# A change to a kernel

A Trainium2 kernel in raw Bass. Each change is traced through the code before it is run; then its result is given, and at the end why.

## The inputs

From the reference program:

~~~python
D_MODEL = 1024
BATCH = 1
SEQ = 256
DEPTH = 4
N_MIXERS = 3
N_A = (DEPTH + 2) // 3
N_B = (DEPTH + 1) // 3
N_C = DEPTH // 3
EPS = 1e-6
GM_CHUNK = 128
GM_GROUPS = 8
GM_INNER = 2 * D_MODEL
GM_GROUP_DIM = GM_INNER // GM_GROUPS
MLA_HEADS = 8
MLA_Q_RANK = D_MODEL // 4
MLA_KV_RANK = D_MODEL // 8
MLA_NOPE = 128
MLA_ROPE = 64
MLA_V = 128
ROPE_THETA = 10000.0
ATTN_BLOCK = 128
HG_HEADS = 8
HG_DK = 128
HG_DV = D_MODEL // HG_HEADS
HG_CHUNK = 64
FF_DIM = 2816
CONV_W = 3
DEPTH_2 = 2
D_MIX = D_MODEL
GROUP_DIM = 64
W_A = D_MIX // 4
W_SSD = D_MIX // 2
W_CONF = D_MIX - W_A - W_SSD
A_CONV = 3
SSD_HEAD_DIM = 64
SSD_HEADS = W_SSD // SSD_HEAD_DIM
SSD_GROUPS = 2
SSD_STATE = 128
SSD_CONV = 4
SSD_CHUNK = 128
SSD_XBC = W_SSD + 2 * SSD_GROUPS * SSD_STATE
CONF_KERNEL = 31
IN_COLS = 3 * W_A + W_SSD + SSD_XBC + SSD_HEADS + 2 * W_CONF
D_FF = ((8 * D_MODEL // 3 + 127) // 128) * 128
N_EXPERTS = 8
TOP_K = 2
D_FF_EXPERT = 7 * D_MODEL // 2
MOE_BLOCK = 128
EPS_2 = 1e-5
def setup_inputs(seed=0):
    out = dict(first_inputs(seed))
    for name, value in second_inputs(seed + 1).items():
        if name != "x":
            out[name + "_2"] = value
    return out
def setup_inputs(seed=0):
    import zlib
    import numpy as np
    out = dict(_drawn_inputs(seed))
    spreads = {}
    factors = {'conf_ln_g_2': 3.507,
     'conf_ln_b_2': 4.223,
     'norm_final_2': 8.125,
     'mla_q_norm_g': 3.006,
     'ssd_norm_w_2': 3.172,
     'norm_ffn_2': 2.934}
    for name, (base, spread) in spreads.items():
        noise = np.random.default_rng([zlib.crc32(name.encode()), seed]).standard_normal(out[name].shape)
        drawn = base * np.exp(spread * noise) if base else spread * noise
        out[name] = __import__('jax').numpy.asarray(drawn.astype(out[name].dtype))
    for name, factor in factors.items():
        out[name] = (out[name] * factor).astype(out[name].dtype)
    return out
~~~

## The kernel

This version passes the check below. Parts that the changes do not touch are left out, as marked.

~~~python
from contextlib import ExitStack
import concourse.bass as bass
from concourse import mybir
import numpy as np
F32 = mybir.dt.float32
I32 = mybir.dt.int32
ALU = mybir.AluOpType
ACT = mybir.ActivationFunctionType
AX_X = mybir.AxisListType.X
P = 128
TOK = 256
D = 1024
KD = D // P
DEPTH, DEPTH_2 = 4, 2
EPS, EPS_2 = 1e-6, 1e-5
FF = 2816
KF = FF // P
GM_INNER, GM_GROUPS = 2048, 8
KG = GM_INNER // P
HEADS = 8
Q_RANK, KV_RANK, NOPE, ROPE = 256, 128, 128, 64
ATT_SCALE = float((NOPE + ROPE) ** -0.5)
ROPE_THETA = 10000.0
W_A, W_SSD, W_CONF = 256, 512, 256
SSD_HEADS, SSD_GROUPS = 8, 2
CONF_KERNEL = 31
EXPERTS, EF = 8, 3584
KE = EF // P
SLOTS = P
PASSES = EXPERTS + (2 * TOK) // (SLOTS + 1)
LEVELS = [128, 64, 32, 16, 8, 4, 2, 1]
NEG = -1e30
RING = 4
SLAB_TILES = 16
ADA_SLABS = DEPTH * 6 * D // 256
ADA_ACT = 6
SLABS = {
# ... lines 38 to 64 left out
STAGES = [("ada", 0), ("gmlp", 0), ("ffn", 0), ("mla", 1), ("ffn", 1), ("hgrn", 2), ("ffn", 2),
# ... lines 66 to 81 left out
COL, NCOL = column_layout()
CONST = {"mask": 0, "ident": 8 * P, "tri": 9 * P, "neg": 10 * P, "ones": 11 * P, "sel": 13 * P,
         "iota": 21 * P, "prior": 22 * P, "expert": 22 * P + 8}
NCONST = 22 * P + 16
class Count:
    def __init__(self, sem):
        self.sem = sem
        self.seen = {}
        self.made = 0
    def tick(self):
        self.made += 1
        return self.sem
    def own(self, eng):
        eng.wait_ge(self.sem, self.made)
    def wait(self, eng, n=1):
        self.seen[eng] = self.seen.get(eng, 0) + n
        eng.wait_ge(self.sem, self.seen[eng])
    def now(self, eng):
        return self.seen.get(eng, 0)
    def skip(self, eng, n):
        self.seen[eng] = self.seen.get(eng, 0) + n
def build(nc, ins, out, stages=STAGES):
# ... lines 104 to 108 left out
    with ExitStack() as ctx:
        def sb(name, shape, dt=F32):
            return ctx.enter_context(nc.sbuf_tensor(name, shape, dt))
        def sem(name):
            return ctx.enter_context(nc.semaphore(name))
        ring = sb("ring", [P, RING, SLAB_TILES * P])
        X = sb("X", [P, KD, TOK])
        H = sb("H", [P, KD, TOK])
        T = sb("T", [P, KD, TOK])
        C = sb("C", [P, 4, 2, TOK])
        A = sb("A", [P, 32, TOK])
        B = sb("B", [P, 64, TOK])
        R = sb("R", [P, 2, TOK])
        MU = sb("MU", [P, TOK])
# ... lines 123 to 137 left out
        ps = [ctx.enter_context(nc.psum_tensor(f"ps{i}", [P, 512], F32)) for i in range(8)]
# ... lines 139 to 143 left out
        def V(name, i=0, n=1):
            return vec[:, COL[name] + i:COL[name] + i + n]
        def sel(h):
            return con[:, CONST["sel"] + h * P:CONST["sel"] + (h + 1) * P]
# ... lines 148 to 154 left out
        free_act = sem("free_act")
# ... lines 156 to 158 left out
        act_done = Count(sem("act_done"))
        act_pe = Count(sem("act_pe"))
        dve_act = Count(sem("dve_act"))
# ... lines 162 to 176 left out
        CREDIT = 4
        freed = {"act": CREDIT, "dve": CREDIT}
        def norm_of(kind, i):
            if kind == "final_1":
                return 0, None, X, COL["final_g"], None, None
            if kind == "final_2":
                return 1, None, H, COL["norm_final_2"], None, None
            if kind in ("hybrid", "swiglu", "moe"):
                return 1, None, H, COL["norm_mix_2" if kind == "hybrid" else "norm_ffn_2"] + i * KD, None, None
            m = i * 48 + (24 if kind == "ffn" else 0)
            return 0, m, H, COL["ffn_g" if kind == "ffn" else "mix_g"] + i * KD, m + KD, m + 2 * KD
        def run(do):
            for kind, i in stages:
                if kind != "ada":
                    do["norm"](norm_of(kind, i))
                if not kind.startswith("final"):
                    do[kind](i)
# ... lines 194 to 198 left out
        SPP = nu + nd
        EV_PE, EV_ACT, EV_ADD = 6, 4, 4
        h_total = KD * sum(norm_of(kind, i)[2] is H for kind, i in stages if kind != "ada")
        block = ctx.enter_context(nc.Block())
        def bank_uses(name):
            n = SLABS[name][0]
            who = {"gm_in": "act", "mla_a": "act", "mla_qb": "act", "mla_kvb": "act", "hg_in": "act",
                   "hy_in": "act"}.get(name, "dve")
            banks = {"ada": 0, "gm_out": 4, "ff_down": 4, "sw_down": 4, "moe_down": 4, "mla_qb": 12,
                     "mla_kvb": 8}.get(name, n)
            return banks, who
        before, total = {}, dict(freed)
# ... lines 211 to 272 left out
        def _(pe):
            mm = nc.tensor.matmul
            def slab_wait(g, r=0):
                pe.wait_ge(w_ready[g % RING], r * 16 + 16 * (g // RING + 1))
            def banks_back(sec):
                pe.wait_ge(free_act, before[sec]["act"])
                pe.wait_ge(free_dve, before[sec]["dve"])
            def bank_wait(sec, m, r=0):
                _, who = bank_uses(sec[0])
                pe.wait_ge({"act": free_act, "dve": free_dve}[who], r + (before[sec][who] + m - 3))
            def pair(bank, slot, src, n=TOK):
                for j in range(2):
                    for k in range(KD):
                        last = mm(bank[:, j * n:(j + 1) * n], ring[:, slot, k * 256 + j * P:k * 256 + j * P + P],
                                  src[:, k, :], start=(k == 0), stop=(k == KD - 1))
                return last
# ... lines 289 to 305 left out
            def deep_body(sec, src, i, kt, per_tile, r0):
# ... lines 307 to 309 left out
                for m in range(2):
                    pe.wait_ge(free_dve, i * 2 + r0[0] + (before[sec]["dve"] + m - 1))
                    for j in range(2):
                        for part in range(per_tile):
# ... lines 314 to 322 left out
            def gemm_deep(sec, src, kt, per_tile):
                banks_back(sec)
                with pe.Fori(0, 2) as i:
                    deep_body(sec, src, i, kt, per_tile, (0, 0))
            def stat(dst, tiles):
                for k, t in enumerate(tiles):
                    last = mm(dst, ones, t, start=(k == 0), stop=(k == len(tiles) - 1))
                return last
            def norm(_):
                for k in range(KD):
                    if k % 2 == 0:
                        dve_pe.wait(pe)
                    last = mm(ps[4][:, 0:TOK], ones, T[:, k, :], start=(k == 0), stop=(k == KD - 1))
                last.then_inc(pe_done.sem, 1)
            def ada(_):
                with pe.Fori(0, ADA_SLABS // 4) as i:
                    for b in range(4):
                        pe.wait_ge(ada_sum, i * 4 + (b + 1))
                        for j in range(2):
                            last = mm(ps[4][:, bass.ds(i * 8 + (2 * b + j), 1)], C[:, b, 0, j * P:(j + 1) * P],
                                      ones[:, 0:1], start=True, stop=True)
                        last.then_inc(slab_done, 1)
                pe.wait_ge(in_ready, 48)
            def gmlp(i):
                j = i // 3
                h_ready.wait(pe, KD)
                gemm(("gm_in", j), H)
                pe.wait_ge(free_act, before[("gm_out", j)]["act"])
                stat(ps[4][:, 0:TOK], [A[:, KG + k, :] for k in range(KG)]).then_inc(pe_done.sem, 1)
                dve_pe.wait(pe)
                stat(ps[4][:, 256:512], [B[:, k, :] for k in range(KG)]).then_inc(pe_done.sem, 1)
                for q in range(KG // 2):
                    act_pe.wait(pe)
                    if q >= 2:
                        act_pe.wait(pe)
                    for k in range(2):
                        for c in range(2):
                            last = nc.tensor.transpose(ps[4 + q % 2][:, (2 * k + c) * P:(2 * k + c + 1) * P],
                                                       A[:, KG + 2 * q + k, c * P:(c + 1) * P], ident)
                    last.then_inc(pe_done.sem, 1)
                act_pe.wait(pe, 2)
                for q in range(KG // 2):
                    if q >= 2:
# ... lines 366 to 374 left out
            def ffn(i):
                h_ready.wait(pe, KD)
                gemm(("ff_up", i), H)
                g_ready.wait(pe, KF)
                gemm_deep(("ff_down", i), A, KF, 2)
            def swiglu(_):
                h_ready.wait(pe, KD)
                gemm(("sw_up", 0), H)
                pe.wait_ge(free_dve, before[("sw_down", 0)]["dve"])
                gemm_deep(("sw_down", 0), A, KF, 2)
            def mla(i):
# ... lines 386 to 408 left out
                for b in range(4):
                    bank_wait(sec, b)
                    for j in range(2):
                        o = (2 * b + j) * P
                        last = mm(ps[b][:, j * TOK:(j + 1) * TOK], ring[:, g % RING, o:o + P], A[:, 2, :],
                                  start=True, stop=True)
                    last.then_inc(pe_done.sem, 1)
                for b in range(4):
                    bank_wait(sec, 4 + b)
                    t, half = b // 2, b % 2
                    last = mm(ps[b][:, :], A[:, 2, t * P:(t + 1) * P],
                              ring[:, g % RING, 1024 + half * 512:1024 + half * 512 + 512], start=True, stop=True)
                    last.then_inc(slab_done if b == 3 else pe_done.sem, 1)
                pe.wait_ge(free_act, before[("mla_o", 0)]["act"])
                dve_pe.wait(pe)
                def scores(h):
                    for q, (lo, hi) in enumerate([(0, P), (P, 384)]):
                        n = hi - lo
                        mm(ps[h % 2][:, lo:hi], B[:, 8 + h, q * P:(q + 1) * P], A[:, 8 + h, 0:n],
                           start=True, stop=False)
                        last = mm(ps[h % 2][:, lo:hi], B[:, 16 + h, q * P:(q + 1) * P], A[:, 3, 0:n],
                                  start=False, stop=True)
                    last.then_inc(pe_done.sem, 1)
                scores(0)
                for h in range(HEADS):
# ... lines 434 to 440 left out
                    last.then_inc(pe_done.sem, 1)
                    act_pe.wait(pe, 2 if h else 1)
                    pt = T[:, 4 + 2 * (h % 2):6 + 2 * (h % 2), :].rearrange("p a t -> p (a t)")
                    v = B[:, 32:40, :].rearrange("p (t a) c -> p t (a c)", t=2)
                    mm(ps[4 + h % 2][:, 0:TOK], v[:, 0, h * P:(h + 1) * P], pt[:, 0:256], start=True, stop=False)
                    mm(ps[4 + h % 2][:, P:TOK], v[:, 1, h * P:(h + 1) * P], pt[:, 256:384], start=False, stop=True)\
                        .then_inc(pe_done.sem, 1)
                act_pe.wait(pe)
                gemm(("mla_o", 0), B[:, 40:48, :])
            def hgrn(i):
# ... lines 451 to 463 left out
                for n, L in enumerate(LEVELS + [0]):
# ... lines 465 to 468 left out
                    for h in range(HEADS):
                        q, k = (B[:, 32 + h, :], B[:, 40 + h, :]) if L else (A[:, h, :], B[:, h, :])
                        if L == 128:
                            last = mm(ps[4 + h // 4][:, (h % 4) * P:(h % 4 + 1) * P], k[:, 0:P], q[:, P:TOK],
                                      start=True, stop=True)
                        else:
                            for t in range(2):
                                o = (h % 2) * TOK + t * P
                                last = mm(ps[4 + h // 2][:, o:o + P], k[:, t * P:(t + 1) * P],
                                          q[:, t * P:(t + 1) * P], start=True, stop=True)
                    last.then_inc(pe_done.sem, 1)
                dve_pe.wait(pe, 2)
                pe.wait_ge(free_act, before[("hg_in", 0)]["act"] + 16)
                iv = A[:, 24:32, :].rearrange("p (t a) c -> p t (a c)", t=2)
                att = B[:, 48:60, :].rearrange("p a c -> p (a c)").rearrange("p (h c) -> p h c", h=HEADS)
                for h in range(HEADS):
                    o = (h % 2) * TOK
                    mm(ps[h // 2][:, o:o + TOK], iv[:, 0, h * P:(h + 1) * P], att[:, h, 0:TOK],
                       start=True, stop=False)
                    last = mm(ps[h // 2][:, o + P:o + TOK], iv[:, 1, h * P:(h + 1) * P], att[:, h, TOK:384],
                              start=False, stop=True)
                    if h % 2:
                        last.then_inc(pe_done.sem, 1)
                dve_pe.wait(pe)
                for b in range(4):
                    last = mm(ps[4 + b][:, :], ones, B[:, 8 + 2 * b:10 + 2 * b, :], start=True, stop=True)
                last.then_inc(pe_done.sem, 1)
                dve_pe.wait(pe)
                gemm(("hg_o", 0), B[:, 32:40, :])
            def hybrid(i):
                h_ready.wait(pe, KD)
                gemm(("hy_in", i), H)
                dve_pe.wait(pe)
                for n in range(4):
                    last = nc.tensor.transpose(ps[4][:, n * P:(n + 1) * P],
                                               B[:, 20 + n // 2, (n % 2) * P:(n % 2 + 1) * P], ident)
                last.then_inc(pe_done.sem, 1)
                act_pe.wait(pe)
                for t in range(2):
                    for n in range(4):
                        last = nc.tensor.transpose(ps[5 + t][:, n * P:(n + 1) * P],
                                                   B[:, 12 + n, t * P:(t + 1) * P], ident)
                last.then_inc(pe_done.sem, 1)
                pe.wait_ge(free_act, before[("hy_out", i)]["act"])
                for g in range(SSD_GROUPS):
                    dst = ps[2 + g]
                    mm(dst[:, 0:TOK], B[:, 16 + g, 0:P], B[:, 18 + g, 0:TOK], start=True, stop=True)
                    last = mm(dst[:, TOK:384], B[:, 16 + g, P:TOK], B[:, 18 + g, P:TOK], start=True, stop=True)
                last.then_inc(pe_done.sem, 1)
                def spread(h):
                    mm(ps[h % 2][:, 0:TOK], sel(h), B[:, 21, :], start=True, stop=True).then_inc(pe_done.sem, 1)
                spread(0)
                dve_pe.wait(pe)
                for h in range(SSD_HEADS):
                    if h + 1 < SSD_HEADS:
                        spread(h + 1)
                    dve_pe.wait(pe)
                    m = T[:, 4 + 2 * (h % 2):6 + 2 * (h % 2), :].rearrange("p a t -> p (a t)")
                    xd = B[:, 24 + h, :]
                    y = ps[4 + h // 2]
                    mm(y[:, 0:TOK], xd[:, 0:P], m[:, 0:TOK], start=(h % 2 == 0), stop=False)
                    last = mm(y[:, P:TOK], xd[:, P:TOK], m[:, TOK:384], start=False, stop=(h % 2 == 1))
                    if h % 2:
                        last.then_inc(pe_done.sem, 1)
                dve_pe.wait(pe)
                for g in range(SSD_GROUPS):
                    last = stat(ps[0][:, g * TOK:(g + 1) * TOK], [B[:, 48 + 2 * g + k, :] for k in range(2)])
                last.then_inc(pe_done.sem, 1)
                dve_pe.wait(pe)
                stat(ps[1][:, 0:TOK], [A[:, 2 + k, :] for k in range(2)]).then_inc(pe_done.sem, 1)
                dve_pe.wait(pe)
                stat(ps[1][:, TOK:512], [A[:, 4 + k, :] for k in range(2)]).then_inc(pe_done.sem, 1)
                act_pe.wait(pe)
                dve_pe.wait(pe)
                gemm(("hy_out", i), B[:, 56:64, :])
            def moe(_):
# ... lines 545 to 557 left out
                chosen = [passes[:, 0, t, 0:EXPERTS] for t in range(2)]
                mm(ps[6][:, 0:8], tri, chosen[0], start=True, stop=True)
                mm(ps[6][:, 8:16], ones, chosen[0], start=True, stop=False)
                mm(ps[6][:, 8:16], tri, chosen[1], start=False, stop=True)
                mm(ps[6][:, 16:24], ones, chosen[0], start=True, stop=False)
                mm(ps[6][:, 16:24], ones, chosen[1], start=False, stop=True).then_inc(pe_done.sem, 1)
                act_pe.wait(pe)
                pe.wait_ge(dve_moe, 1)
                def gather():
                    for k in range(KD):
                        for t in range(2):
                            last = mm(ps[6 + k // 4][:, (k % 4) * SLOTS:(k % 4 + 1) * SLOTS],
                                      h_tok[:, t, k * P:(k + 1) * P], place[:, t * SLOTS:(t + 1) * SLOTS],
                                      start=(t == 0), stop=(t == 1))
                    last.then_inc(pe_moe, 1)
                gather()
                up, down = ("moe_up", 0), ("moe_down", 0)
                gu, gd, f0 = first_slab[up], first_slab[down], before[up]["dve"]
                pe.wait_ge(plan_ready, 1)
                count = pe.value_load(plan_i[0:1, PASSES:PASSES + 1], min_val=EXPERTS, max_val=PASSES)
                with pe.Fori(0, count) as p:
# ... lines 579 to 606 left out
                    for m in range(4):
                        if m >= 2:
                            pe.wait_ge(dve_add, p * EV_ADD + m)
                        for j in range(2):
                            o = (2 * m + j) * P
                            last = mm(ps[6 + m % 2][:, j * TOK:(j + 1) * TOK], y_slot[:, o:o + P], gplace_t,
                                      start=True, stop=True)
                        last.then_inc(pe_moe, 1)
            pe.wait_ge(con_ready, 16)
# ... lines 616 to 618 left out
        def _(act):
            af = nc.scalar.activation
            def step(ins):
                ins.then_inc(act_step.tick(), 1)
                act_step.own(act)
            def evac(sec, func, dst, count=None, m0=0):
                g0 = first_slab[sec] + m0
                count = count or SLABS[sec[0]][0]
                rounds = count // 4
                s = 0
                if rounds > 1:
                    with act.Fori(0, rounds) as i:
                        for b in range(4):
                            act.wait_ge(slab_done, i * 4 + (g0 + b + 1))
                            af(dst(i * 4 + b), ps[b][:, :], func).then_inc(free_act, 1)
                    s = rounds * 4
                for t in range(s, count):
                    act.wait_ge(slab_done, g0 + t + 1)
                    af(dst(t), ps[t % 4][:, :], func).then_inc(free_act, 1)
            def root(dst, src, n, e=0):
                return af(dst, src, ACT.Sqrt, bias=eps[:, e:e + 1], scale=1.0 / n)
            def tiles(buf, m0=0):
                return lambda m: buf[:, bass.ds(m * 2 + m0, 2), :].rearrange("p a t -> p (a t)")
            def norm(arg):
                e, shift = arg[0], arg[1]
                pe_done.wait(act)
                root(R[:, 0, :], ps[4][:, 0:TOK], D, e).then_inc(act_done.tick(), 1)
                if shift is not None:
                    for k in range(KD):
                        dve_act.wait(act)
                        af(H[:, k, :], T[:, k, :], ACT.Identity, bias=mod[:, shift + k:shift + k + 1])\
                            .then_inc(h_ready.sem, 1)
            def ada(_):
                af(cact[:, :], V("c", 0, KD), ACT.Silu).then_inc(act_done.tick(), 1)
                act_done.own(act)
                with act.Fori(0, ADA_SLABS // 4) as i:
                    for b in range(4):
                        act.wait_ge(w_ready[b], i * 16 + 16)
                        for k in range(ADA_ACT):
                            w = ring[:, b, k * 256:(k + 1) * 256]
                            ins = af(w, w, ACT.Copy, scale=cact[:, k:k + 1])
                        ins.then_inc(ada_scaled, 1)
                act.wait_ge(con_ready, 16)
                act.wait_ge(in_ready, 48)
            def gmlp(i):
# ... lines 664 to 667 left out
                root(R[:, 0, :], ps[4][:, 256:512], GM_INNER).then_inc(act_done.tick(), 1)
                dve_act.wait(act)
                for k in range(KG):
                    ins = af(A[:, KG + k, :], A[:, KG + k, :], ACT.Identity,
                             bias=V("gm_ln_b", j * KG + k), scale=V("gm_ln_g", j * KG + k))
                    if k % 2:
                        ins.then_inc(act_pe.tick(), 1)
                        q = k // 2
                        if q >= 1:
# ... lines 677 to 679 left out
            def copy_vt(q):
                pe_done.wait(act)
                af(B[:, 16 + 2 * q:18 + 2 * q, :].rearrange("p a t -> p (a t)"), ps[4 + q % 2][:, :],
                   ACT.Copy).then_inc(act_pe.tick(), 1)
            def ffn(i):
                sec = ("ff_up", i)
                g0 = first_slab[sec]
                f0 = before[sec]["dve"]
                def one(m, b, i4):
                    act.wait_ge(slab_done, i4 + (g0 + b + 1))
                    act.wait_ge(free_dve, i4 + (f0 + b))
                    for half in range(2):
                        c = m * 8 + (COL["ff_conv"] + i * KF * 8 + half * 4)
                        ins = af(C[:, b % 4, half, :], ps[b % 4][:, half * TOK:(half + 1) * TOK], ACT.Identity,
                                 bias=vec[:, bass.ds(c + 3, 1)], scale=vec[:, bass.ds(c + 2, 1)])
                    ins.then_inc(act_conv, 1)
                    act.wait_ge(free_dve, i4 + (f0 + b + 1))
                    af(C[:, b % 4, 0, :], C[:, b % 4, 0, :], ACT.Silu).then_inc(silu_done.sem, 1)
                with act.Fori(0, KF // 4) as r:
                    for b in range(4):
# ... lines 700 to 702 left out
            def swiglu(_):
                g0 = first_slab[("sw_up", 0)]
                with act.Fori(0, KF // 4) as i:
                    for b in range(4):
                        act.wait_ge(slab_done, i * 4 + (g0 + b + 1))
                        af(C[:, b, 0, :], ps[b][:, 0:TOK], ACT.Silu).then_inc(silu_done.sem, 1)
                for m in range(KF // 4 * 4, KF):
                    act.wait_ge(slab_done, g0 + m + 1)
                    af(C[:, m % 4, 0, :], ps[m % 4][:, 0:TOK], ACT.Silu).then_inc(silu_done.sem, 1)
            def mla(_):
                dve_act.wait(act)
                af(B[:, 60, :], B[:, 60, :], ACT.Sin)
                af(B[:, 61, :], B[:, 61, :], ACT.Sin).then_inc(act_done.tick(), 1)
# ... lines 716 to 720 left out
                for m in range(12):
# ... lines 722 to 725 left out
                    af(B[:, 8 + 2 * m:10 + 2 * m, :].rearrange("p a t -> p (a t)"), ps[m % 4][:, :], ACT.Copy)\
                        .then_inc(free_act, 1)
                g = first_slab[("mla_kvb", 0)]
                for b in range(4):
                    pe_done.wait(act)
                    af(A[:, 8 + 2 * b:10 + 2 * b, :].rearrange("p a t -> p (a t)"), ps[b][:, :], ACT.Copy)\
                        .then_inc(free_act, 1)
                for b in range(4):
                    if b == 3:
# ... lines 735 to 737 left out
                    af(B[:, 32 + 2 * b:34 + 2 * b, :].rearrange("p a t -> p (a t)"), ps[b][:, :], ACT.Copy)\
                        .then_inc(free_act, 1)
                for h in range(HEADS):
                    s = T[:, 2 * (h % 2):2 * (h % 2) + 2, :].rearrange("p a t -> p (a t)")
                    dve_act.wait(act)
                    o = 8 * (h % 2)
                    af(s[:, 0:P], s[:, 0:P], ACT.Exp, bias=small[:, o + 2:o + 3], accum_out=small[:, o + 4:o + 5])
                    af(s[:, P:384], s[:, P:384], ACT.Exp, bias=small[:, o + 3:o + 4],
                       accum_out=small[:, o + 5:o + 6]).then_inc(act_done.tick(), 1)
                    if h + 1 < HEADS:
                        pe_done.skip(act, 1)
                    if h == 0:
                        pe_done.skip(act, 1)
                    pe_done.wait(act)
                    af(T[:, 4 + 2 * (h % 2):6 + 2 * (h % 2), :].rearrange("p a t -> p (a t)")[:, 0:384],
                       ps[2 + h % 2][:, 0:384], ACT.Copy).then_inc(act_pe.tick(), 1)
                    pe_done.wait(act)
                    af(B[:, 40 + h, :], ps[4 + h % 2][:, 0:TOK], ACT.Copy).then_inc(act_pe.tick(), 1)
            def hgrn(_):
                dve_act.wait(act)
                af(lbs[:, 0:4, :], lbs[:, 0:4, :], ACT.Exp).then_inc(act_done.tick(), 1)
                evac(("hg_in", 0), ACT.Copy, tiles(A), count=12)
                act.wait_ge(free_act, before[("hg_in", 0)]["act"] + 12)
                af(A[:, 8:16, :], A[:, 8:16, :], ACT.Sigmoid).then_inc(act_done.tick(), 1)
                g0 = first_slab[("hg_in", 0)] + 12
                iv = A[:, 24:32, :].rearrange("p (t a) c -> p t (a c)", t=2)
                for b in range(4):
                    act.wait_ge(slab_done, g0 + b + 1)
                    af(iv[:, :, b * TOK:(b + 1) * TOK], ps[b][:, :].rearrange("p (t c) -> p t c", t=2), ACT.Copy)\
                        .then_inc(free_act, 1)
                dve_act.wait(act)
                af(B[:, 8:16, :], B[:, 8:16, :], ACT.Ln).then_inc(act_done.tick(), 1)
                for _ in LEVELS:
                    dve_act.wait(act)
                    step(af(B[:, 24:32, :], B[:, 24:32, :], ACT.Abs))
                    af(B[:, 24:32, :], B[:, 24:32, :], ACT.Exp, scale=-1.0).then_inc(act_done.tick(), 1)
                pe_done.skip(act, len(LEVELS) + 1)
                for b in range(4):
                    pe_done.wait(act)
                    af(B[:, 2 * b:2 * b + 2, :].rearrange("p a t -> p (a t)"), ps[b][:, :], ACT.Copy)\
                        .then_inc(free_act, 1)
                af(B[:, 24:32, :], A[:, 16:24, :], ACT.Silu)
                pe_done.wait(act)
                for b in range(4):
                    ins = root(B[:, 16 + 2 * b:18 + 2 * b, :].rearrange("p a t -> p (a t)"), ps[4 + b][:, :], P)
                ins.then_inc(act_done.tick(), 1)
            def hybrid(i):
                evac(("hy_in", i), ACT.Copy, tiles(A))
                dve_act.wait(act)
                step(af(B[:, 20, :], B[:, 20, :], ACT.Exp))
                af(B[:, 20, :], B[:, 20, :], ACT.Ln, bias=ones[:, 0:1])
                af(small[:, 0:1], V("a_log", i), ACT.Exp).then_inc(act_done.tick(), 1)
                pe_done.wait(act)
                af(B[:, 22:24, :].rearrange("p a t -> p (a t)"), ps[4][:, :], ACT.Copy).then_inc(act_done.tick(), 1)
                dve_act.wait(act)
                af(B[:, 12:20, :], B[:, 4:12, :], ACT.Silu).then_inc(act_pe.tick(), 1)
                af(B[:, 40:44, :], A[:, 6:10, :], ACT.Silu)
                af(A[:, 20:22, :], A[:, 20:22, :], ACT.Sigmoid).then_inc(act_done.tick(), 1)
                pe_done.skip(act, 2)
                for h in range(SSD_HEADS):
                    dve_act.wait(act)
                    m = T[:, 4 + 2 * (h % 2):6 + 2 * (h % 2), :].rearrange("p a t -> p (a t)")[:, 0:384]
                    af(m, m, ACT.Exp).then_inc(act_done.tick(), 1)
                pe_done.skip(act, SSD_HEADS + SSD_HEADS // 2)
                pe_done.wait(act)
                root(B[:, 52:54, :].rearrange("p a t -> p (a t)"), ps[0][:, :], 256, 1).then_inc(act_done.tick(), 1)
                pe_done.skip(act, 1)
                pe_done.wait(act)
                root(R[:, 0, :], ps[1][:, TOK:512], W_CONF, 1).then_inc(act_done.tick(), 1)
                dve_act.wait(act)
                for k in range(2):
                    ins = af(B[:, 62 + k, :], A[:, 2 + k, :], ACT.Silu, bias=V("conf_ln_b", i * 2 + k),
                             scale=V("conf_ln_g", i * 2 + k))
                ins.then_inc(act_pe.tick(), 1)
            def moe(_):
                pe_done.skip(act, 1)
                dve_act.wait(act)
                af(small[:, 40:42], small[:, 38:40], ACT.Exp).then_inc(act_done.tick(), 1)
                pe_done.wait(act)
                for n in range(4):
                    ins = af(B[:, 8 + 2 * n:10 + 2 * n, :].rearrange("p a t -> p (a t)"), ps[n][:, :], ACT.Copy)
                ins.then_inc(act_pe.tick(), 1)
                def copy_gathered():
                    for n in range(2):
                        ins = af(B[:, 16 + 2 * n:18 + 2 * n, :].rearrange("p a t -> p (a t)"), ps[6 + n][:, :],
                                 ACT.Copy)
                    ins.then_inc(act_moe, 1)
                pe_done.skip(act, 1)
                act.wait_ge(pe_moe, 1)
                copy_gathered()
                g0 = first_slab[("moe_up", 0)]
                act.wait_ge(plan_ready, 1)
                count = act.value_load(plan_i[0:1, PASSES:PASSES + 1], min_val=EXPERTS, max_val=PASSES)
                with act.Fori(0, count) as p:
                    with act.Fori(0, nu // 4) as i:
                        for b in range(4):
                            act.wait_ge(slab_done, p * SPP + i * 4 + (g0 + b + 1))
                            af(C[:, b, 0, 0:SLOTS], ps[b][:, 0:SLOTS], ACT.Silu).then_inc(silu_done.sem, 1)
                    act.wait_ge(pe_moe, p * EV_PE + 2)
                    copy_gathered()
                    act.wait_ge(pe_moe, p * EV_PE + 3)
                    af(gplace_t, ps[5][:, 256:512], ACT.Copy).then_inc(act_moe, 1)
                    for n in range(2):
# ... lines 841 to 847 left out
        def _(dve):
            tt, ts, stt = nc.vector.tensor_tensor, nc.vector.tensor_scalar, nc.vector.scalar_tensor_tensor
            def step(ins):
                ins.then_inc(dve_step.tick(), 1)
                dve_step.own(dve)
            def wide(ap, n):
                return ap.rearrange("p (o t) -> p o t", o=1).to_broadcast([P, n, TOK])
            def residual(sec, per_bank, gated):
                g0 = first_slab[sec]
                for m in range(4):
# ... lines 858 to 867 left out
                    ins.then_inc(free_dve, 1)
                    dve.wait_ge(free_dve, before[sec]["dve"] + m + 1)
                    square(m)
                squared[0] = True
            squared = [False]
            def square(m):
                xs = X[:, 2 * m:2 * m + 2, :]
                tt(T[:, 2 * m:2 * m + 2, :], xs, xs, ALU.mult).then_inc(dve_pe.tick(), 1)
            def norm(arg):
                _, shift, dst, gain, scale, gate = arg
                pe_done.skip(dve, 1)
                if not squared[0]:
                    for m in range(KD // 2):
                        square(m)
                squared[0] = False
                if shift is not None:
                    stt(out=acol[:, :], in0=mod[:, scale:scale + KD], scalar=1.0, in1=vec[:, gain:gain + KD],
# ... lines 885 to 888 left out
                for k in range(KD):
# ... lines 890 to 893 left out
                    if shift is not None:
                        ins.then_inc(dve_act.tick(), 1)
                    elif dst is X:
                        if k == KD - 1:
# ... lines 898 to 916 left out
            def gmlp(i):
# ... lines 918 to 927 left out
                step(nc.vector.reciprocal(R[:, 0, :], R[:, 0, :]))
                tt(v, v, wide(R[:, 0, :], KG), ALU.mult).then_inc(dve_act.tick(), 1)
                pe_done.skip(dve, KG // 2)
                for q in range(KG // 2):
# ... lines 932 to 937 left out
                    tt(u, u, t, ALU.mult).then_inc(dve_pe.tick(), 1)
                residual(("gm_out", j), 2, True)
            def ffn(i):
                sec = ("ff_up", i)
                def one(m, b, i4):
                    dve.wait_ge(act_conv, i4 + (i * KF + b + 1))
                    for d in (1, 2):
                        for half in range(2):
                            c = m * 8 + (COL["ff_conv"] + i * KF * 8 + half * 4)
                            o = C[:, b % 4, half, d:TOK]
                            ins = stt(out=o, in0=ps[b % 4][:, half * TOK:(half + 1) * TOK - d],
# ... lines 949 to 952 left out
                    ins.then_inc(free_dve, 1)
                    dve.wait_ge(free_dve, i4 + (before[sec]["dve"] + b + 1))
                    dve.wait_ge(silu_done.sem, i4 + (silu_done.now(dve) + b + 1))
                    tt(A[:, bass.ds(m * 1, 1), :], C[:, b % 4, 0:1, :], C[:, b % 4, 1:2, :], ALU.mult)\
# ... lines 957 to 962 left out
                silu_done.skip(dve, KF)
                residual(("ff_down", i), 4, True)
            def swiglu(_):
                s0 = silu_done.now(dve)
                with dve.Fori(0, KF // 4) as i:
                    for b in range(4):
                        dve.wait_ge(silu_done.sem, i * 4 + (s0 + b + 1))
                        tt(A[:, bass.ds(i * 4 + b, 1), :].rearrange("p a t -> p (a t)"), C[:, b, 0, :],
                           ps[b][:, TOK:512], ALU.mult).then_inc(free_dve, 1)
                for m in range(KF // 4 * 4, KF):
                    dve.wait_ge(silu_done.sem, s0 + m + 1)
                    tt(A[:, m, :], C[:, m % 4, 0, :], ps[m % 4][:, TOK:512], ALU.mult).then_inc(free_dve, 1)
                silu_done.skip(dve, KF)
                residual(("sw_down", 0), 4, False)
            def mla(_):
                ang, k, s, c = B[:, 62, :], B[:, 63, :], B[:, 60, :], B[:, 61, :]
# ... lines 979 to 987 left out
                ts(c, k, float(np.pi / 2), None, ALU.add)
                ts(s, ang, V("rope_sign"), None, ALU.mult).then_inc(dve_act.tick(), 1)
                act_done.wait(dve)
                dve.wait_ge(free_act, before[("mla_a", 0)]["act"] + 3)
                tt(B[:, 0:3, :], A[:, 0:3, :], A[:, 0:3, :], ALU.mult).then_inc(dve_pe.tick(), 1)
                tt(B[:, 3, :], A[:, 3, :], c, ALU.mult)
# ... lines 994 to 1001 left out
                ins.then_inc(dve_pe.tick(), 1)
                dve.wait_ge(free_act, before[("mla_qb", 0)]["act"] + 12)
                tt(B[:, 16:24, :], B[:, 16:24, :], wide(c, 8), ALU.mult)
                step(tt(B[:, 24:32, :], B[:, 24:32, :], wide(s, 8), ALU.mult))
                tt(B[:, 16:24, :], B[:, 16:24, :], B[:, 24:32, :], ALU.add).then_inc(dve_pe.tick(), 1)
                pe_done.skip(dve, 1 + 9 + 7)
                for h in range(HEADS):
# ... lines 1009 to 1018 left out
                    step(nc.vector.tensor_reduce(small[:, o + 1:o + 2], s_[:, P:384], AX_X, ALU.max))
                    ts(small[:, o + 2:o + 4], small[:, o:o + 2], -1.0, None, ALU.mult).then_inc(dve_act.tick(), 1)
                    act_done.wait(dve)
                    step(nc.vector.reciprocal(small[:, o + 6:o + 8], small[:, o + 4:o + 6]))
# ... lines 1023 to 1026 left out
                    pe_done.skip(dve, 2)
                residual(("mla_o", 0), 1, True)
            def hgrn(_):
                lb = lbs[:, 0:4, :]
                src = vec[:, COL["hg_lb"]:COL["hg_lb"] + DEPTH * KD].rearrange("p (d k) -> p d k", d=DEPTH)
                step(tt(lbs[:, 4:6, :], src[:, 0:2, :], src[:, 2:4, :], ALU.max))
                step(tt(lbs[:, 4, :], lbs[:, 4, :], lbs[:, 5, :], ALU.max))
                tt(lb, src, lbs[:, 4:5, :].to_broadcast([P, 4, KD]), ALU.subtract).then_inc(dve_act.tick(), 1)
                act_done.wait(dve)
                step(tt(lbs[:, 4:6, :], lbs[:, 0:2, :], lbs[:, 2:4, :], ALU.add))
# ... lines 1037 to 1045 left out
                step(ins)
                ts(B[:, 0:8, :], B[:, 8:16, :], -1.0, 1.0, ALU.mult, ALU.add).then_inc(dve_act.tick(), 1)
                act_done.wait(dve)
                for k in range(KD):
# ... lines 1050 to 1073 left out
                    else:
                        ins = tt(att[:, :, 0:3:2, :], att[:, :, 0:3:2, :], t4, ALU.add)
                        if n == len(LEVELS):
                            ins.then_inc(dve_pe.tick(), 1)
                        else:
                            step(ins)
                for n, L in enumerate(LEVELS):
                    g = 8 * TOK // (2 * L)
                    bv = bc.rearrange("p (g l) -> p g l", l=2 * L)
                    if n:
                        dve_pe.own(dve)
                    tt(dd.rearrange("p (g l) -> p g l", l=2 * L), bv,
                       bv[:, :, L - 1:L].to_broadcast([P, g, 2 * L]), ALU.subtract).then_inc(dve_act.tick(), 1)
                    if n:
                        gather(n - 1)
                    act_done.wait(dve)
                    tt(B[:, 32:40, :], A[:, 0:8, :], B[:, 24:32, :], ALU.mult)
                    tt(B[:, 40:48, :], B[:, 0:8, :], B[:, 24:32, :], ALU.mult).then_inc(dve_pe.tick(), 1)
                gather(len(LEVELS) - 1)
                gather(len(LEVELS))
                dve.wait_ge(free_act, before[("hg_in", 0)]["act"] + 20)
                tt(B[:, 8:16, :], B[:, 0:8, :], B[:, 0:8, :], ALU.mult).then_inc(dve_pe.tick(), 1)
                pe_done.skip(dve, 5)
                act_done.wait(dve)
                step(nc.vector.reciprocal(B[:, 16:24, :], B[:, 16:24, :]))
                step(stt(out=B[:, 0:8, :], in0=B[:, 0:8, :], scalar=V("hg_norm"), in1=B[:, 16:24, :],
                         op0=ALU.mult, op1=ALU.mult))
                tt(B[:, 32:40, :], B[:, 0:8, :], B[:, 24:32, :], ALU.mult).then_inc(dve_pe.tick(), 1)
                residual(("hg_o", 0), 1, True)
            def causal_conv(dst, src, n, col, taps, bias):
                for k in range(n):
                    w = col(k)
                    if bias:
                        ins = ts(dst(k), src(k), vec[:, w + taps - 1:w + taps], vec[:, w + taps:w + taps + 1],
                                 ALU.mult, ALU.add)
                    else:
                        ins = ts(dst(k), src(k), vec[:, w + taps - 1:w + taps], None, ALU.mult)
                for d in range(1, taps):
                    step(ins)
                    for k in range(n):
                        c = col(k) + taps - 1 - d
                        ins = stt(out=dst(k)[:, d:TOK], in0=src(k)[:, 0:TOK - d], scalar=vec[:, c:c + 1],
                                  in1=dst(k)[:, d:TOK], op0=ALU.mult, op1=ALU.add)
                return ins
            def hybrid(i):
                dve.wait_ge(free_act, before[("hy_in", i)]["act"] + SLABS["hy_in"][0])
                step(ts(B[:, 22, :], A[:, 22, :], V("dt_bias", i), None, ALU.add))
                step(ts(B[:, 21, :], B[:, 22, :], -1.0, None, ALU.mult))
                tt(B[:, 20, :], B[:, 21, :], B[:, 22, :], ALU.min).then_inc(dve_act.tick(), 1)
                step(ts(B[:, 22, :], B[:, 22, :], 0.0, None, ALU.max))
                nc.vector.memset(B[:, 24:32, :], 0.0)
                act_done.wait(dve)
                step(tt(B[:, 20, :], B[:, 20, :], B[:, 22, :], ALU.add))
                step(ts(B[:, 23, :], B[:, 20, :], small[:, 0:1], -1.0, ALU.mult, ALU.mult))
                nc.vector.tensor_tensor_scan(B[:, 21, :], ones_wide, B[:, 23, :], 0.0, ALU.mult, ALU.add)\
                    .then_inc(dve_pe.tick(), 1)
                causal_conv(lambda k: B[:, 4 + k, :], lambda k: A[:, 10 + k, :], 8,
                            lambda k: COL["conv_ssd"] + (i * 8 + k) * 5, 4, True).then_inc(dve_act.tick(), 1)
                step(tt(B[:, 0:2, :], A[:, 2:4, :], A[:, 4:6, :], ALU.mult))
                step(causal_conv(lambda k: B[:, 2 + k, :], lambda k: B[:, k, :], 2,
                                 lambda k: COL["conv_a"] + (i * 2 + k) * 3, 3, False))
                tt(B[:, 56:58, :], A[:, 0:2, :], B[:, 2:4, :], ALU.mult)
                act_done.wait(dve)
                act_done.wait(dve)
                pe_done.wait(dve, 2)
                cols = B[:, 22:24, :].rearrange("p a (r c) -> p (a r) c", c=P)
                for h in range(SSD_HEADS):
                    for t in range(2):
                        o = t * P + (h % 2) * 64
                        ins = ts(B[:, 24 + h, o:o + 64], ps[5 + t][:, h * 64:(h + 1) * 64],
                                 cols[:, t, h:h + 1], None, ALU.mult)
                ins.then_inc(dve_pe.tick(), 1)
                pe_done.wait(dve)
                cb = B[:, 32:35, :].rearrange("p a c -> p (a c)").rearrange("p (g c) -> p g c", g=2)
                for g in range(SSD_GROUPS):
                    tt(cb[:, g, 0:P], ps[2 + g][:, 0:P], tri, ALU.mult)
                    nc.vector.tensor_copy(cb[:, g, P:TOK], ps[2 + g][:, P:TOK])
                    ins = tt(cb[:, g, TOK:384], ps[2 + g][:, TOK:384], tri, ALU.mult)
                step(ins)
                for h in range(SSD_HEADS):
                    pe_done.wait(dve, 2 if h >= 3 and h % 2 else 1)
                    m = T[:, 4 + 2 * (h % 2):6 + 2 * (h % 2), :].rearrange("p a t -> p (a t)")[:, 0:384]
                    ts(m[:, 0:TOK], ps[h % 2][:, 0:TOK], cols[:, 2, h:h + 1], 0.0, ALU.subtract, ALU.min)
                    ts(m[:, TOK:384], ps[h % 2][:, P:TOK], cols[:, 3, h:h + 1], 0.0, ALU.subtract, ALU.min)\
                        .then_inc(dve_act.tick(), 1)
                    act_done.wait(dve)
                    tt(m, m, cb[:, h // 4, :], ALU.mult).then_inc(dve_pe.tick(), 1)
                pe_done.wait(dve)
                for p in range(4):
                    ins = stt(out=B[:, 36 + p, :], in0=B[:, 12 + p, :], scalar=V("d_skip", i * 4 + p),
                              in1=ps[4 + p][:, 0:TOK], op0=ALU.mult, op1=ALU.add)
                step(ins)
                step(tt(B[:, 44:48, :], B[:, 36:40, :], B[:, 40:44, :], ALU.mult))
                tt(B[:, 48:52, :], B[:, 44:48, :], B[:, 44:48, :], ALU.mult).then_inc(dve_pe.tick(), 1)
                step(tt(A[:, 18:20, :], A[:, 18:20, :], A[:, 20:22, :], ALU.mult))
                causal_conv(lambda k: A[:, 2 + k, :], lambda k: A[:, 18 + k, :], 2,
                            lambda k: COL["conf_conv"] + (i * 2 + k) * 32, CONF_KERNEL, True)\
                    .then_inc(dve_pe.tick(), 1)
                pe_done.wait(dve, 2)
                step(ts(MU[:, :], ps[1][:, 0:TOK], 1.0 / W_CONF, None, ALU.mult))
                step(tt(A[:, 2:4, :], A[:, 2:4, :], wide(MU[:, :], 2), ALU.subtract))
                tt(A[:, 4:6, :], A[:, 2:4, :], A[:, 2:4, :], ALU.mult).then_inc(dve_pe.tick(), 1)
                act_done.wait(dve)
                step(nc.vector.reciprocal(B[:, 52:54, :], B[:, 52:54, :]))
                for p in range(4):
                    ins = stt(out=B[:, 58 + p, :], in0=B[:, 44 + p, :], scalar=V("ssd_norm", i * 4 + p),
                              in1=B[:, 52 + p // 2, :], op0=ALU.mult, op1=ALU.mult)
                ins.then_inc(dve_pe.tick(), 1)
                pe_done.skip(dve, 1)
                act_done.wait(dve)
                step(nc.vector.reciprocal(R[:, 0, :], R[:, 0, :]))
                tt(A[:, 2:4, :], A[:, 2:4, :], wide(R[:, 0, :], 2), ALU.mult).then_inc(dve_act.tick(), 1)
                residual(("hy_out", i), 1, False)
            def moe(_):
                lg, eq, one, two, l2, gt = [rt[:, n, :, :] for n in range(6)]
# ... lines 1189 to 1191 left out
                def each(col):
                    return col.rearrange("p (t o) -> p t o", o=1).to_broadcast([P, 2, EXPERTS])
                def best(hot, logits, top):
                    step(nc.vector.tensor_reduce(top, logits, AX_X, ALU.max))
                    step(tt(eq, logits, each(top), ALU.is_equal))
                    step(tt(eq, eq, prior, ALU.mult))
                    step(nc.vector.tensor_reduce(pick, eq, AX_X, ALU.max))
                    step(tt(hot, eq, each(pick), ALU.is_equal))
# ... lines 1200 to 1206 left out
                tt(chosen, one, two, ALU.add).then_inc(dve_pe.tick(), 1)
                tt(small[:, 38:40], m2, m1, ALU.subtract).then_inc(dve_act.tick(), 1)
                act_done.wait(dve)
                step(ts(small[:, 42:44], small[:, 40:42], 1.0, None, ALU.add))
# ... lines 1211 to 1236 left out
                def put(dst, what, at):
                    for t in range(2):
                        ins = ts(dst[:, t * SLOTS:(t + 1) * SLOTS], iota, passes[:, 1, t, at],
                                 passes[:, what, t, at], ALU.is_equal, ALU.mult)
                    return ins
                put(place, 0, slice(0, 1)).then_inc(dve_moe, 1)
                f0, s0 = before[("moe_up", 0)]["dve"], silu_done.now(dve)
                dve.wait_ge(plan_ready, 1)
                count = dve.value_load(plan_i[0:1, PASSES:PASSES + 1], min_val=EXPERTS, max_val=PASSES)
# ... lines 1246 to 1263 left out
            for b in range(CREDIT):
                nc.vector.memset(small[:, 48 + b:49 + b], 0.0).then_inc(free_act, 1)
                nc.vector.memset(small[:, 56 + b:57 + b], 0.0).then_inc(free_dve, 1)
            dve.wait_ge(vec_ready, 16)
            run({"norm": norm, "ada": ada, "gmlp": gmlp, "ffn": ffn, "mla": mla, "hgrn": hgrn,
                 "hybrid": hybrid, "swiglu": swiglu, "moe": moe})
def columns(v):
    v = np.ascontiguousarray(v).reshape(-1, P)
    return v.T
def pairs(w):
    n = w.shape[1] // 256
    return w.reshape(KD, P, n, 256).transpose(2, 1, 0, 3).reshape(n, P, KD * 256)
def gate_and_value(w):
    k, n = w.shape
    return w.reshape(k, 2, n // 256, P).transpose(0, 2, 1, 3).reshape(k, n)
def deep(w, tiles):
    parts = w.shape[0] // P // tiles
    return w.reshape(parts, tiles, P, 8, P).transpose(3, 0, 2, 1, 4).reshape(8 * parts, P, tiles * P)
def lay_out(v):
    f = {k: np.asarray(a) for k, a in v.items()}
    def zeros(*shape):
        return np.zeros(shape, np.float32)
# ... lines 1286 to 1317 left out
    def taps(w, b, tiles):
        rows = [w] if b is None else [w, b[None]]
        w = np.concatenate(rows)
        return w.reshape(w.shape[0], tiles, P).transpose(2, 1, 0).reshape(P, -1)
    def padded(x):
        return np.concatenate([x, zeros(P - SSD_HEADS)]).reshape(P, 1)
# ... lines 1324 to 1327 left out
    vectors = {
# ... lines 1329 to 1332 left out
        "final_g": columns(f["final_g"]), "norm_mix_2": columns(f["norm_mix_2"]),
        "conv_a": np.concatenate([taps(w, None, 2) for w in f["conv_a_w_2"]], 1),
        "conv_ssd": np.concatenate([taps(w, b, 8) for w, b in zip(f["conv_ssd_w_2"], f["conv_ssd_b_2"])], 1),
        "dt_bias": np.concatenate([padded(x) for x in f["dt_bias_2"]], 1),
        "a_log": np.concatenate([padded(x) for x in f["a_log_2"]], 1),
# ... lines 1338 to 1345 left out
    }
    assert [(n, COL[n]) for n in vectors] == list(COL.items())
    a["vectors"] = np.concatenate(list(vectors.values()), 1)
    s, t = np.arange(P)[:, None], np.arange(P)[None, :]
# ... lines 1350 to 1362 left out
def kernel(**inputs):
# ... lines 1364 to 1366 left out
    from concourse.bass_utils import run_bass_kernel_spmd as _run
    nc = _bacc.Bacc("TRN2", target_bir_lowering=False, num_devices=1)
    arrays = lay_out(inputs)
    ins = {k: nc.dram_tensor(k, x.shape, _mybir.dt.from_np(x.dtype), kind="ExternalInput").ap()
           for k, x in arrays.items()}
    out = nc.dram_tensor("out", (P, KD, TOK), _mybir.dt.float32, kind="ExternalOutput").ap()
# ... lines 1373 to 1377 left out
~~~

## The check

Each version is built for the chip and then run in the instruction-level simulator with its race detector on. The run must end, and the outputs must be finite and agree with the reference within bounds. A version can fail by a data race, a semaphore race, a deadlock, NaN or inf, wrong values, a read of memory that it has not written, or a refusal by the build. The simulator fills memory that was never written with NaN and refuses most reads of bytes that still belong to an earlier tile.

## Change 1, to the kernel above

~~~diff
--- before.py
+++ after.py
@@ -783,16 +783,17 @@
                 ins.then_inc(act_done.tick(), 1)
             def hybrid(i):
                 evac(("hy_in", i), ACT.Copy, tiles(A))
+                act.wait_ge(free_act, before[("hy_in", i)]["act"] + SLABS["hy_in"][0])
+                dve_act.wait(act)
+                af(B[:, 12:20, :], B[:, 4:12, :], ACT.Silu).then_inc(act_pe.tick(), 1)
+                af(B[:, 40:44, :], A[:, 6:10, :], ACT.Silu)
+                af(A[:, 20:22, :], A[:, 20:22, :], ACT.Sigmoid).then_inc(act_done.tick(), 1)
                 dve_act.wait(act)
                 step(af(B[:, 20, :], B[:, 20, :], ACT.Exp))
                 af(B[:, 20, :], B[:, 20, :], ACT.Ln, bias=ones[:, 0:1])
                 af(small[:, 0:1], V("a_log", i), ACT.Exp).then_inc(act_done.tick(), 1)
                 pe_done.wait(act)
                 af(B[:, 22:24, :].rearrange("p a t -> p (a t)"), ps[4][:, :], ACT.Copy).then_inc(act_done.tick(), 1)
-                dve_act.wait(act)
-                af(B[:, 12:20, :], B[:, 4:12, :], ACT.Silu).then_inc(act_pe.tick(), 1)
-                af(B[:, 40:44, :], A[:, 6:10, :], ACT.Silu)
-                af(A[:, 20:22, :], A[:, 20:22, :], ACT.Sigmoid).then_inc(act_done.tick(), 1)
                 pe_done.skip(act, 2)
                 for h in range(SSD_HEADS):
                     dve_act.wait(act)
@@ -1116,24 +1117,24 @@
                                   in1=dst(k)[:, d:TOK], op0=ALU.mult, op1=ALU.add)
                 return ins
             def hybrid(i):
+                dve.wait_ge(free_act, before[("hy_in", i)]["act"] + 9)
+                causal_conv(lambda k: B[:, 4 + k, :], lambda k: A[:, 10 + k, :], 8,
+                            lambda k: COL["conv_ssd"] + (i * 8 + k) * 5, 4, True).then_inc(dve_act.tick(), 1)
+                step(tt(B[:, 0:2, :], A[:, 2:4, :], A[:, 4:6, :], ALU.mult))
+                step(causal_conv(lambda k: B[:, 2 + k, :], lambda k: B[:, k, :], 2,
+                                 lambda k: COL["conv_a"] + (i * 2 + k) * 3, 3, False))
+                tt(B[:, 56:58, :], A[:, 0:2, :], B[:, 2:4, :], ALU.mult)
                 dve.wait_ge(free_act, before[("hy_in", i)]["act"] + SLABS["hy_in"][0])
                 step(ts(B[:, 22, :], A[:, 22, :], V("dt_bias", i), None, ALU.add))
                 step(ts(B[:, 21, :], B[:, 22, :], -1.0, None, ALU.mult))
                 tt(B[:, 20, :], B[:, 21, :], B[:, 22, :], ALU.min).then_inc(dve_act.tick(), 1)
                 step(ts(B[:, 22, :], B[:, 22, :], 0.0, None, ALU.max))
                 nc.vector.memset(B[:, 24:32, :], 0.0)
-                act_done.wait(dve)
+                act_done.wait(dve, 2)
                 step(tt(B[:, 20, :], B[:, 20, :], B[:, 22, :], ALU.add))
                 step(ts(B[:, 23, :], B[:, 20, :], small[:, 0:1], -1.0, ALU.mult, ALU.mult))
                 nc.vector.tensor_tensor_scan(B[:, 21, :], ones_wide, B[:, 23, :], 0.0, ALU.mult, ALU.add)\
                     .then_inc(dve_pe.tick(), 1)
-                causal_conv(lambda k: B[:, 4 + k, :], lambda k: A[:, 10 + k, :], 8,
-                            lambda k: COL["conv_ssd"] + (i * 8 + k) * 5, 4, True).then_inc(dve_act.tick(), 1)
-                step(tt(B[:, 0:2, :], A[:, 2:4, :], A[:, 4:6, :], ALU.mult))
-                step(causal_conv(lambda k: B[:, 2 + k, :], lambda k: B[:, k, :], 2,
-                                 lambda k: COL["conv_a"] + (i * 2 + k) * 3, 3, False))
-                tt(B[:, 56:58, :], A[:, 0:2, :], B[:, 2:4, :], ALU.mult)
-                act_done.wait(dve)
                 act_done.wait(dve)
                 pe_done.wait(dve, 2)
                 cols = B[:, 22:24, :].rearrange("p a (r c) -> p (a r) c", c=P)
~~~

### Trace

1. Hunks in order.
 - ACT `hybrid`: adds `act.wait_ge(free_act, before + SLABS["hy_in"][0])`. It moves the second `dve_act.wait`, the Silu B[4:12]→B[12:20] (act_pe tick), the Silu A[6:10]→B[40:44] and the Sigmoid A[20:22] (act_done tick) ahead of the softplus chain on B[20], small[0] and the ps[4] copy to B[22:24].
 - DVE `hybrid`: adds `dve.wait_ge(free_act, before + 9)`. It moves the SSD conv (A[10:18]→B[4:12], dve_act tick), B[0:4] and B[56:58] ahead of the dt chain. `act_done.wait(dve)` becomes a wait of 2, and one later wait goes.

2. Does 9 cover the reads of A? `tiles(A)` sends evacuation m to A[2m:2m+2], so nine increments cover tiles 0 to 17. The conv reads A[10+k] for k=0..7, which is 10 to 17; conv_a and the gate read A[0:6]. IN_COLS is 768+512+1024+8+512 = 2824, so 12 slabs of 256 columns, in three rounds of four. The ninth increment is round 2, b=0, and the ScalarE queue is strict FIFO per the Trainium skill's PSUM page. Evacuations 9 to 11 write A[18:24], which is disjoint. A[22] is still read only after the full wait.

3. Could the ACT moves read its own evacuations too early? The DVE conv now proves only nine of them. A[20:22] is evacuation 10 and A[6:10] is 3 and 4; the added wait on all 12 `free_act` increments orders both. Every increment it needs is issued earlier on ACT, or by DVE as credits, so it cannot block.

4. dve_act pairing. DVE ticks: conv, then `min`. ACT waits: first before Silu B[4:12], second before Exp B[20]. They match by position. The conv's last stt carries the tick, with the earlier ones ahead of it on the same queue. The head count of eight later ticks is unchanged.

5. act_done pairing. ACT ticks: Sigmoid, a_log Exp, B[22:24] copy. DVE's wait of 2 reaches the a_log Exp, so B[20] from Ln and small[0] are ready for `tt(B[20]...)` and the next ts. The following single wait reaches the copy, before `cols` is read. Three ticks against three waits leaves the head-loop numbers unchanged.

6. Is there a cycle? ACT evacuates; DVE conv; ACT Silu and Sigmoid; DVE `min`, which needs only evacuations; ACT Exp/Ln; DVE scan ticks dve_pe; PE transposes into ps[4]; ACT copies; DVE proceeds. PE then meets `act_pe.wait`, already satisfied. `pe_done.wait(dve, 2)` gets the ps[4] and ps[5]/ps[6] increments. No link points backward.

7. The act_pe tick used to come after the ACT copy out of ps[4]; now it comes before it. Can PE overwrite or collide on ps[4]? After act_pe, PE writes ps[5], ps[6], then ps[2], ps[3] and ps[0]. Its next ps[4] write is `y = ps[4 + h // 2]` at h=0, behind two dve_pe waits. The first matches the xd tick, which DVE issues after the third act_done wait, that is, after the copy. The order holds through DVE.

8. Early act_pe data: PE transposes B[12:16] and multiplies B[16:20], both written by the Silu that carries the tick. B[20] and B[21] for the ps[4] transposes come under the scan's tick; B[20]'s add was stepped earlier.

9. Does the ACT copy overwrite B[22:24] while DVE uses it? B[22] is last read by the stepped add; B[23] by the scan, whose completion starts the PE chain leading to the copy.

10. DVE neighbours. Skill: the DRAIN does not make a same-engine read-after-write safe. B[0:2] is stepped before conv_a; inside `causal_conv` each tap steps; conv_a is stepped before B[56:58]. The conv output is not read by the next DVE op. The memset of B[24:32] precedes two stepped ops and an act_done wait before the xd writes.

11. Earlier starts over old B data: DVE writes B[0:12] and B[56:58] once nine slabs are evacuated. The gemm's slabs follow `h_ready`, and `gemm(("hy_in", i), H)` reads H, not B. A previous hy_out read of B[56:64] precedes its residual and the next norm. The gemm and residual bodies are partly left out, but their sources are named.

12. Operands keep their engines and memories; no space grows. Arithmetic is unchanged, so values should match. The riskiest new access is PE's ps[4] write against the ACT copy, closed by `act_done.wait(dve)` before the xd tick. The forecast is a pass.

Verdict before the run: it passes the check (chance of passing: 92 in 100).

### Result

The version passed the check.

## Why change 1 passed

A near version failed with a data race:

~~~text
RaceCondition: Single-core race (core 0)
READ(A) without proper synchronization with prior op WRITE(A) which is Activation instruction #1111, but this READ is only synchronized with Activation instructions through #1109.
Prior Instruction I-6358 : ACT Activation out=[dt.float32@A_set:R[Activation_tmp_6356][[8192, 128], [1, 512]]] in=[dt.float32@ps2_set:[[512, 128], [1, 512]], 0, 1, 0] func=ActivationFunctionType.Copy  update:S[free_act]++1
Current Instruction I-6378 : ACT Activation out=[dt.float32@A_set+5120:[[8192, 128], [1, 512]]] in=[dt.float32@A_set+5120:[[8192, 128], [1, 512]], 0, 1, 0] func=ActivationFunctionType.Sigmoid  update:S[act_done]++1
~~~

From that version to this one:

~~~diff
--- before.py
+++ after.py
@@ -784,4 +784,5 @@
             def hybrid(i):
                 evac(("hy_in", i), ACT.Copy, tiles(A))
+                act.wait_ge(free_act, before[("hy_in", i)]["act"] + SLABS["hy_in"][0])
                 dve_act.wait(act)
                 af(B[:, 12:20, :], B[:, 4:12, :], ACT.Silu).then_inc(act_pe.tick(), 1)
~~~

The weak point is `af(A[:, 20:22, :], A[:, 20:22, :], ACT.Sigmoid)`. ACT now runs it after a single `dve_act.wait(act)`, and the DVE tick it waits for follows `dve.wait_ge(free_act, ... + 9)`. Nine increments cover evacuations m=0 to 8, so A[0:18]. A[20:22] comes from m=10, the eleventh evacuation.

The near version lacked only the `act.wait_ge(free_act, before + SLABS["hy_in"][0])` line. Its message fits: the Sigmoid at A_set+5120 (20 × 256) reads what the Copy out of ps2 (10 % 4 = 2) wrote as Activation #1111, while synchronization reaches #1109. With consecutive numbering #1109 is m=8, the ninth. The added wait asks for every `hy_in` evacuation, m=10 included.

In the kernel before the change DVE waited for the full `SLABS["hy_in"][0]` before any tick, so the `dve_act` waits ahead of the Sigmoid carried that order.

The rule, from the message: a reader on the writer's own engine still needs a semaphore path to the write, or an explicit drain between them. The Trainium skill gives stale reads on silicon for two consecutive VectorE ops with no semaphore between them, and a stale ScalarE accumulator read; this exact ACT pair on a chip is not run.

The trace in hindsight. The forecast was right. Step 3 decided it: nine increments no longer cover A[20:22], evacuation 10, and the added wait does; the near run reports exactly that pair. Step 3's count of A[6:10] as evacuations 3 and 4 recounts, and those two already lie within the nine. Step 7 leaves out ps[1], which `spread(1)` writes before the h=0 `y`; the ps[4] conclusion stands. The slab count of 12 in step 2 comes from IN_COLS, since `SLABS` is left out, and step 11 leans on partly left-out `gemm`, `norm` and `residual`. The pass settles for the simulator the tick pairing and ps[4] order of steps 4 to 7; a chip is not run.

To carry over. When a producer-side wait on another engine is loosened to a partial count, recheck every read that relied on it through a later tick, including reads on the engine that wrote the data, against the last evacuation they need.
